# A change to a kernel

A Trainium2 kernel in raw Bass. Each change is traced through the code before it is run; then its result is given, and at the end why.

## The inputs

From the reference program:

~~~python
D_MODEL = 1024
BATCH = 1
SEQ = 1024
DEPTH = 2
GRID_W = 64
CTX_LEN = 256
N_EVEN = (DEPTH + 1) // 2
N_ODD = DEPTH // 2
N_MOD = 6
EPS = 1e-6
POOL_WINDOWS = (2, 4, 8, 16)
N_POOL = 4
POOL_GROUP = 3 * D_MODEL // 16
POOL_WIDTH = N_POOL * POOL_GROUP
FOURIER_WIDTH = D_MODEL // 4
AB_WIDTH = POOL_WIDTH + FOURIER_WIDTH
HEAD_DIM = 64
N_Q_HEADS = D_MODEL // 128
N_KV_HEADS = N_Q_HEADS // 4
GQA_GROUP = N_Q_HEADS // N_KV_HEADS
WINDOW = 128
BLOCK = 128
ROPE_THETA = 10000.0
RWKV_HEADS = D_MODEL // 128
RWKV_WIDTH = RWKV_HEADS * HEAD_DIM
DECAY_LORA = 64
AAA_LORA = 64
GATE_LORA = 128
GN_EPS = 64e-5
ATT_WIDTH = N_Q_HEADS * HEAD_DIM
KV_WIDTH = N_KV_HEADS * HEAD_DIM
CD_SIZES = (ATT_WIDTH, KV_WIDTH, KV_WIDTH, 3 * RWKV_WIDTH, DECAY_LORA, AAA_LORA, GATE_LORA)
CD_WIDTH = 2560
CD_OUT = ATT_WIDTH + RWKV_WIDTH
D_FF = 2816
kernel_name = 'hybrid_pool_fourier_swa_rwkv7_dit'
~~~

The reference program's inputs, by name, type and shape:

~~~text
x: float32 [1, 1024, 1024]
c: float32 [1, 1024]
ctx: float32 [1, 256, 1024]
c_ctx: float32 [1024]
ada_w: float32 [2, 1024, 6144]
ada_b: float32 [2, 6144]
norm1: float32 [2, 1024]
norm2: float32 [2, 1024]
ffn_up: float32 [2, 1024, 5632]
ffn_conv: float32 [2, 3, 5632]
ffn_down: float32 [2, 2816, 1024]
ab_w_in: float32 [1, 1024, 1024]
pool_w: float32 [1, 4, 192, 192]
pool_scale: float32 [1, 768]
fourier_w: float32 [1, 256, 256]
ab_w_out: float32 [1, 1024, 1024]
cd_w_in: float32 [1, 1024, 2560]
q_norm: float32 [1, 64]
k_norm: float32 [1, 64]
attn_sink: float32 [1, 8]
rwkv_conv: float32 [1, 3, 1536]
rwkv_w0: float32 [1, 2, 512]
rwkv_w2: float32 [1, 2, 64, 512]
rwkv_a0: float32 [1, 2, 512]
rwkv_a2: float32 [1, 2, 64, 512]
rwkv_k_k: float32 [1, 512]
rwkv_k_a: float32 [1, 512]
rwkv_r_k: float32 [1, 8, 64]
rwkv_lnx_w: float32 [1, 512]
rwkv_lnx_b: float32 [1, 512]
rwkv_g_up: float32 [1, 128, 512]
cd_w_out: float32 [1, 1024, 1024]
~~~

## The kernel

This version passes the check below. Parts that the changes do not touch are left out, as marked.

~~~python
import numpy as np
import concourse.bass as bass
from concourse import mybir
ALU = mybir.AluOpType
ACT = mybir.ActivationFunctionType
AX = mybir.AxisListType
F32 = mybir.dt.float32
F32R = mybir.dt.float32r
P = 128
D = 1024
KT = D // P
SEQ = 1024
CTX = 256
NT = SEQ + CTX
# ... lines 15 to 18 left out
GROUPS = FT // 2
# ... lines 20 to 27 left out
    def __init__(self, eng, sem, base=0):
        self.eng, self.sem, self.n, self.base = eng, sem, 0, base
# ... lines 30 to 33 left out
class Kernel:
    def __init__(self, nc, a, out):
# ... lines 36 to 65 left out
        self.ps = nc.psum_tensor("ps", [P, 2, 4, 512], F32).__enter__()
    def place(self, name, shape, dt, at=None):
# ... lines 68 to 72 left out
    def sem(self, name):
        sem = self.nc.alloc_semaphore(name)
        self.sems.append(sem)
        return sem
# ... lines 77 to 80 left out
    def S(self, name):
# ... lines 82 to 94 left out
        self.K, self.dram, self.nblk = K, dram, nblk
# ... lines 96 to 108 left out
        K = self.K
# ... lines 110 to 116 left out
    mm = None
    w = slice(sub * P, (sub + 1) * P)
    for n, (wt, x) in enumerate([(K.whi, xhi), (K.whi, xlo), (K.wlo, xhi)]):
        for c, (at, width) in enumerate(cols):
# ... lines 121 to 123 left out
def bank_cols(K, slot, cols=COLS):
# ... lines 125 to 131 left out
        mm = pe.matmul(bank[32 * j:32 * j + 32, :], K.cond[:, k, :], piece[:, i * 512:(i + 1) * 512],
                       start=k == 0, stop=k == KT - 1)
# ... lines 134 to 136 left out
        mm = pe.transpose(bank[:, b * P:(b + 1) * P], row[:, b * P:(b + 1) * P], K.eye[:, :])
# ... lines 138 to 145 left out
def gains_of(dve, K, n):
    part = 1 if n % 2 == 0 else 4
    g = K.S("norm").rearrange("p (n k) -> p n k", n=4)
    for c in range(2):
        ins = dve.scalar_tensor_tensor(K.gs[:, n, :, c], K.mod[:, n // 2, part * KT:(part + 1) * KT, c],
                                       1.0, g[:, n, :], ALU.add, ALU.mult)
    return ins
class NormStream:
# ... lines 154 to 157 left out
        self.K, self.n = K, n
        tag = f"ns{n}"
        self.acc = K.place(f"{tag}_acc", [P, NT], F32, at=at)
        self.sq = K.place(f"{tag}_sq", [P, 2, NT], F32, at=at + 5120)
# ... lines 162 to 167 left out
    def bank(self, c):
        return self.K.ps[:, c % 2, 3, :]
# ... lines 170 to 179 left out
        K = self.K
# ... lines 181 to 190 left out
        at, w, _ = self.CHUNKS[c]
# ... lines 192 to 199 left out
        at, w, _ = self.CHUNKS[c]
# ... lines 201 to 204 left out
        at, w, _ = self.CHUNKS[c]
# ... lines 206 to 209 left out
        at, w, _ = self.CHUNKS[c]
# ... lines 211 to 217 left out
        at, w, _ = self.CHUNKS[c]
# ... lines 219 to 229 left out
        at, w, _ = self.CHUNKS[c]
# ... lines 231 to 243 left out
        at, w, _ = self.CHUNKS[c]
# ... lines 245 to 249 left out
        at, w, _ = self.CHUNKS[c]
# ... lines 251 to 262 left out
        mm = pe.matmul(K.ps[:, slot, c, 0:width], wt[:, s, w], x[:, k, at:at + width],
                       start=start and n == 0, stop=stop and n == 2)
    return mm
class TokenNorm(NormStream):
    def __init__(self, K, n, n_chunks, added, t_at=None):
        self.K, self.n, self.added = K, n, added
# ... lines 269 to 272 left out
        self.sq = K.place(f"{tag}_sq", [P, 2, 512], F32, at=K.t_at + 2048)
# ... lines 274 to 280 left out
        at, w, _ = self.CHUNKS[c]
# ... lines 282 to 290 left out
    def dve_acc(self, dve, c, m):
# ... lines 292 to 296 left out
        dve.tensor_tensor(acc, acc, self.sq[:, m % 2, 0:w], ALU.add).then_inc(self.acc_done, 1)
# ... lines 298 to 318 left out
def start_phase(K):
    nc, a = K.nc, K.a
    K.za = K.place("za", [P, 6, PW], F32, at=K.s_at)
    K.zb = K.place("zb", [P, 2, NT], F32, at=K.s_at + 4 * 6 * PW)
# ... lines 323 to 340 left out
    with nc.Block() as block:
# ... lines 342 to 466 left out
        def _(dve):
# ... lines 468 to 491 left out
            dve.tensor_tensor(K.eye2[:, :], K.eye[:, 0:64], K.eye[:, 64:128], ALU.add).then_inc(gains, 1)
# ... lines 493 to 497 left out
def add_gated(dve, K, layer, part, m, slot, segs):
    for c, (at, n) in enumerate(segs):
        ins = dve.scalar_tensor_tensor(K.h[:, m, at:at + n], bank_cols(K, slot)[:, at:at + n],
                                       K.part(layer, part, m, c), K.h[:, m, at:at + n], ALU.mult, ALU.add)
    return ins
class OutProduct:
    def __init__(self, K, tag, dram, layer, n_chunks, y_dram):
        self.K, self.dram, self.layer, self.y_dram = K, dram, layer, y_dram
# ... lines 506 to 518 left out
        K = self.K
# ... lines 520 to 523 left out
        at = SEQ + (k % 2) * P
        return (K.uhi, K.ulo)[part][:, 4 * (m - 3 - self.n_side) + k // 2, at:at + P]
    def block(self, part, m):
        K = self.K
# ... lines 528 to 542 left out
    def divide(self, pool):
        K = self.K
        for m in range(KT):
# ... lines 546 to 548 left out
            pool.tensor_tensor(hi, raw, K.zero[:, 0:1].rearrange("p (a b) -> p a b", a=1).to_broadcast([P, 4, 256]),
                               ALU.add).then_inc(self.hi_done, 1)
# ... lines 551 to 553 left out
        at, w, _ = self.chunks[c]
# ... lines 555 to 559 left out
        K = self.K
        at, w, _ = self.chunks[c]
# ... lines 562 to 565 left out
        K = self.K
        at, w, _ = self.chunks[c]
# ... lines 568 to 586 left out
    def dve(self, dve):
        K, norm = self.K, self.norm
# ... lines 589 to 591 left out
        for c, (at, w, cond) in enumerate(self.chunks):
            for m in range(KT):
# ... lines 594 to 596 left out
                dve.scalar_tensor_tensor(K.h[:, m, at:at + w], K.ps[:, m % 2, c, 0:w], K.part(self.layer, 2, m, cond),
                                         K.h[:, m, at:at + w], ALU.mult, ALU.add).then_inc(self.added, 1)
# ... lines 599 to 629 left out
    for at, n in segs:
# ... lines 631 to 640 left out
        self.K = K
# ... lines 642 to 675 left out
        K, W, norm = self.K, self.W, self.norm
        for c, (at, w) in enumerate(COLS[:2]):
# ... lines 678 to 700 left out
        K, norm, st, rc = self.K, self.norm, self.st, self.K.S("rconv")
# ... lines 702 to 747 left out
        K, norm, st, rc = self.K, self.norm, self.st, self.K.S("rconv")
# ... lines 749 to 758 left out
def ffn_phase(K, tag, dram, layer, cols, segs, y_dram=None, out=None):
# ... lines 760 to 764 left out
    G = GROUPS
# ... lines 766 to 779 left out
        at = tap0 + t * 44 + (q % 2) * FT + q // 2 + 2 * g
# ... lines 781 to 798 left out
    with nc.Block() as block:
        @block.sync
        def _(sp):
# ... lines 802 to 809 left out
            else:
                sp.wait_ge(W.split, 6 * G)
                nxt.W.load(sp)
        @block.gpsimd
        def _(pool):
# ... lines 815 to 837 left out
            def down_end():
                pool.wait_ge(up_done, 4 * G)
# ... lines 840 to 849 left out
        def _(pe):
# ... lines 851 to 901 left out
            def down_end():
                pe.wait_ge(W.split, 6 * G)
                pe.wait_ge(act_ready, 2 * G)
                for c, (at, width, _) in enumerate(chunks):
                    for m in range(KT):
                        if c == 0 and m < 2:
                            pe.wait_ge(added, 8 * (G - 1) + m - 1)
# ... lines 909 to 944 left out
        def _(dve):
            per_conv = 2 * len(segs) - 1
            per_group = 2 * (2 * per_conv + 2)
            def activation(own, g, par, f):
                dve.wait_ge(conv_done, 4 * g + 2 * f + 2)
                dve.wait_ge(silu_done, 2 * g + f + 1)
                own.link(dve.tensor_tensor(cv[:, 1, 0:n_tok], cv[:, 1, 0:n_tok], cv[:, 0, 0:n_tok], ALU.mult))
                if not is_early(g) and f == 0:
                    dve.wait_ge(down_done, 8 * (g - 1))
                own.link(dve.tensor_copy(K.act_hi[:, par, f, 0:n_tok], cv[:, 1, 0:n_tok]))
                dve.tensor_tensor(K.act_lo[:, par, f, 0:n_tok], cv[:, 1, 0:n_tok],
                                  K.act_hi[:, par, f, 0:n_tok], ALU.subtract).then_inc(act_ready, 1)
# ... lines 957 to 965 left out
            def down(g, par):
                for m in range(KT):
                    dve.wait_ge(down_done, 8 * g + m + 1)
                    if m == 1:
                        h = K.h[:, m, 0:SEQ].rearrange("p (b c) -> p b c", b=2)
                        ins = dve.scalar_tensor_tensor(h, K.ps[:, :, 3, :], K.part(layer, 5, m, 0), h, ALU.mult, ALU.add)
                        if ctx:
                            h = K.h[:, m, SEQ:NT]
                            ins = dve.scalar_tensor_tensor(h, K.ps[:, 1, 2, 0:CTX], K.part(layer, 5, m, 1), h, ALU.mult,
                                                           ALU.add)
                        ins.then_inc(added, 1)
# ... lines 977 to 980 left out
            def down_end():
                for c, (at, w, cond) in enumerate(chunks):
                    for m in range(KT):
# ... lines 984 to 986 left out
                        dve.scalar_tensor_tensor(K.h[:, m, at:at + w], K.ps[:, m % 2, c, 0:w], K.part(layer, 5, m, cond),
                                                 K.h[:, m, at:at + w], ALU.mult, ALU.add).then_inc(end_added, 1)
# ... lines 989 to 995 left out
def pool_fourier_phase(K):
# ... lines 997 to 1003 left out
    G = K.place("dft_g", [P, 2, 512], F32, at=K.u_at + 26624)
# ... lines 1005 to 1017 left out
    yb_done, dve_own, pooled, ya_done, y_out, y_hi, y_split = [
        K.sem(f"mix_{x}") for x in ("yb", "dve_own", "pooled", "ya", "y_out", "y_hi", "y_split")]
# ... lines 1020 to 1034 left out
    with nc.Block() as block:
# ... lines 1036 to 1054 left out
        def _(pe):
# ... lines 1056 to 1068 left out
            def turn(quad, bank):
                pe.wait_ge(row_out, quad - 2)
                ada_turn(pe, K, bank, row).then_inc(turned, 1)
# ... lines 1072 to 1121 left out
            for half in range(2):
                for o, ins in outs:
                    m = 3 * half + o
                    pe.wait_ge(y_out, max(2, m + 1))
# ... lines 1126 to 1142 left out
        def _(act):
            act.wait_ge(g_done, 1)
            act.copy(G[:, :, :], K.ps[:, 0, 0:2, :]).then_inc(g_out, 1)
# ... lines 1146 to 1155 left out
            for n, m in enumerate(order):
# ... lines 1157 to 1162 left out
                if m >= 6:
                    act.copy(even[:, m - 6, :], K.ps[:, 0, 2 * (m - 6), :])
                    act.copy(yt[:, HALF:HALF + 1], K.ps[:, 1, m - 6, CTX:CTX + 1])
                    act.copy(yt[:, SEQ:NT], K.ps[:, 1, m - 6, 0:CTX]).then_inc(y_out, 1)
                else:
                    act.activation(yt[:, :], bank_cols(K, m % 2), ACT.Identity,
                                   scale=K.S("pool_scale")[:, m:m + 1]).then_inc(y_out, 1)
# ... lines 1170 to 1172 left out
        def _(dve):
# ... lines 1174 to 1200 left out
            for n, m in enumerate(order):
# ... lines 1202 to 1209 left out
                dve.wait_ge(y_out, n + 1)
# ... lines 1211 to 1222 left out
def attention_phase(K, g):
    nc, a = K.nc, K.a
    NB = SEQ // P
    at = [K.u_at]
# ... lines 1227 to 1237 left out
    sq = K.place("att_sq", [P, 3, NT], F32, at=K.w_at)
# ... lines 1239 to 1260 left out
    S = lambda n: K.sem("att_" + n)
    sq_done, summed, root_done, rms_done, rms_spread, normed, turned, cos_done, roped, dve_own = [
        S(x) for x in ("sq", "sum", "root", "rms", "rms_spread", "normed", "turned", "cos", "roped",
                       "dve_own")]
# ... lines 1265 to 1267 left out
        S(x) for x in ("vt", "vt_out", "ones", "consts", "hi", "lo_pool", "lo_dve", "q_factor")]
    scored, maxed, neg_done, neg_turned, neg_spread, keyed, exp_done, es_done = [
        S(x) for x in ("scored", "maxed", "neg", "neg_turned", "neg_spread", "keyed", "exp", "sink_exp")]
    pv_done, scaled, y_turned, y_out, stored = [S(x) for x in ("pv", "scaled", "y_turned", "y_out", "stored")]
# ... lines 1272 to 1285 left out
    with nc.Block() as block:
        @block.sync
        def _(sp):
# ... lines 1289 to 1296 left out
            sp.wait_ge(y_out, NB)
# ... lines 1298 to 1327 left out
        def _(pe):
# ... lines 1329 to 1407 left out
            def turn_out(i):
                pe.wait_ge(scaled, i + 1)
                if i >= 1:
                    pe.wait_ge(y_out, i)
# ... lines 1412 to 1426 left out
            for i in range(NB):
# ... lines 1428 to 1430 left out
                if i >= 3:
                    pe.wait_ge(y_out, i - 2)
# ... lines 1433 to 1452 left out
        def _(act):
            def square(x, n):
                act.wait_ge(k_in if x == 2 else q_in[x], 32 if x == 2 else 16)
                act.activation(sq[:, x, 0:n], X[:, x, 0:n], ACT.Square).then_inc(sq_done, 1)
            def root(i, x, n):
                act.wait_ge(summed, i + 1)
                sums = K.ps[:, 1, 0, 2 * col0[x]:2 * (col0[x] + n)].rearrange("p (t h) -> p t h", h=2)
# ... lines 1460 to 1478 left out
            def out(i):
                act.wait_ge(y_turned, i + 1)
                act.copy(yo[:, :, i * P:(i + 1) * P],
                         yT_ps.rearrange("p (x c) -> p x c", x=2)).then_inc(y_out, 1)
# ... lines 1483 to 1499 left out
        def _(dve):
# ... lines 1501 to 1521 left out
            for j in range(ROT):
# ... lines 1523 to 1533 left out
                dve.tensor_tensor(X[:, x, c:c + w], t1[:, j % 2, 0, 0:w], t1[:, j % 2, 1, 0:w],
                                  ALU.add).then_inc(roped, 1)
# ... lines 1536 to 1596 left out
CL = 64
NC = NT // CL
NL = SEQ // CL
TOK = NT // P
DECAY = float(np.exp(-0.5))
PAIRS = 4
TILES = PAIRS * TOK
RGROUPS = TILES // 2
LV = 5
NS = 3
GAP = 5
STAGES = 5 + 2 * LV
GN_EPS = 64e-5
class Rwkv:
    def __init__(self, K):
        self.K = K
        self.at, self.low = K.u_at, K.w_at
        keep, low = self.keep, self.low_keep
# ... lines 1615 to 1626 left out
        self.G = keep("G", [P, 2, NC, CL])
        self.HP = keep("HP", [P, 2, NC, CL])
        self.Q = keep("Q", [P, 2, SEQ])
        self.Y = keep("Y", [P, SEQ])
        self.bonus = keep("bonus", [P, 2, SEQ])
        self.gate = keep("gate", [P, 2, SEQ])
        self.pend = keep("pend", [P, 2, 2, NC])
        self.S = keep("S", [P, 2, 2, CL])
# ... lines 1635 to 1642 left out
        self.cx = keep("cx", [P, 2, 256])
        self.e1 = keep("e1", [P, 2, 256])
        self.kk = keep("kk", [P, 256])
# ... lines 1646 to 1652 stand in the diff
        self.level = keep("level", [P, 7, CL])
        self.mats = keep("mats", [P, PAIRS, 3, P])
        self.vec = keep("vec", [P, PAIRS, 10])
        self.der = keep("der", [P, PAIRS, 6])
# ... lines 1657 to 1663 left out
    def keep(self, name, shape):
        t = self.K.place("rw_" + name, shape, F32, at=self.at)
        self.at += -(-4 * int(np.prod(shape[1:])) // 32) * 32
        assert self.at <= self.K.s_end, (name, self.at - self.K.s_end)
        return t
# ... lines 1669 to 1673 left out
def rwkv_phase(K):
    nc, a = K.nc, K.a
    R = Rwkv(K)
    TS, AZ, M, PX, TW, XT0, XT, X = R.TS, R.AZ, R.M, R.PX, R.TW, R.XT0, R.XT, R.X
    def sems(name, n=NS):
        return [K.sem(f"rw_{name}{s}") for s in range(n)]
    turned, tm_out, pairs, masked, xt0_out, crossed, m_out = [sems(n) for n in (
        "turned", "tm_out", "pairs", "masked", "xt0_out", "crossed", "m_out")]
    p_done, p_out, sq_done, xt_out, w_done, w_out, o_done, o_out, y_out = [sems(n) for n in (
        "p_done", "p_out", "sq_done", "xt_out", "w_done", "w_out", "o_done", "o_out", "y_out")]
    kwa_in, r_in, gl_in = [sems(n, 2) for n in ("kwa_in", "r_in", "gl_in")]
    v_in = sems("v_in", 3)
# ... lines 1686 to 1696 stand in the diff
    ORDER = [[8, 9] + list(range(8)), [9, 8] + list(range(7, -1, -1))]
    def token_tile(i):
        return ORDER[i // TOK % 2][i % TOK]
# ... lines 1700 to 1704 left out
        return group_cols(g) < SEQ
    def latents_upto(g):
        return sum(latent_group(x) for x in range(g + 1))
# ... lines 1708 to 1714 stand in the diff
    def follow(k):
        i, e = (k - 16) // GAP, (k - 16) % GAP
        return (i // TOK, 2 * (i % TOK) + e // 2) if k >= 16 and i < TILES and e in (0, 2) else None
    def trail(k):
        if k >= 5 * TILES + 10:
            n = k - 5 * TILES - 6
            return (PAIRS - 1, n) if n < NC else None
        i, e = (k - 1) // GAP - TOK, (k - 1) % GAP
        return (i // TOK, 2 * (i % TOK) + e // 2) if i >= 0 and e in (0, 2) and i % TOK < (2 if i // TOK == PAIRS - 1 else TOK) else None
    def tail_slot(p, j):
        return 5 * TILES + 10 + 4 * j if p == PAIRS - 1 else 50 * (p + 1) + 10 * j + 9
# ... lines 1726 to 1732 stand in the diff
        return (j - 1 if p % 2 else 4 - j) * 256
    def tails_before(p, j):
        return 4 * p + j - 1
# ... lines 1736 to 1741 left out
    def b1_job(k):
        g, r = prep(k)
        if g is not None and (r == SPREAD or r == BONUS and latent_group(g)):
# ... lines 1745 to 1752 stand in the diff
        for age in range(NS):
            x = tile_at(k, age)
            if x is not None and 3 <= x[1] < 3 + 2 * LV and x[1] % 2:
# ... lines 1756 to 1758 left out
    def z_at(k):
        return any(x is not None and x[1] == ZSTEP for x in [tile_at(k, age) for age in range(NS)])
    def uses_b2(k):
        g, r = prep(k)
        return g is not None and (r in LORA or r == SUMS or r == GATE and latent_group(g)) or tail_at(k, 1) is not None
    def direction(which, p):
        return p % 2 if which == 0 else 1 - p % 2
    B1_USED, B2_USED = {}, {}
    for k in range(FIRST, LAST):
        B1_USED[k] = sum(uses_b1(x) for x in range(FIRST, k))
# ... lines 1769 to 1789 left out
        return b1_after(slot_of(g, BONUS))
    def gate_read(g):
        while not latent_group(g):
            g -= 1
# ... lines 1794 to 1800 stand in the diff
        return b2_after(tail_step(n, 1))
    def scale_read(n):
        return b1_after(tail_step(n, 2))
    AGES = "NMO"
    BETA, KAPPA, VALUE, BR, KA, KR = 0, 4, 8, 10, 14, 18
    def at(kind, h, d):
        return kind + 2 * d + h
# ... lines 1808 to 1814 stand in the diff
        return K.ps[:, s // 2, 2 * (s % 2) + b, :]
    def banks(s):
        return K.ps[:, s // 2, 2 * (s % 2):2 * (s % 2) + 2, :]
# ... lines 1818 to 1820 left out
    def over_heads(m):
        return m.rearrange("p (o d) c -> p o d c", o=1).to_broadcast([P, 2, 2, CL])
    def both_ways(x):
        return x.rearrange("p (o c) -> p o c", o=1).to_broadcast([P, 2, 256])
    def y_turns(s, turn):
        return sum(latent(token_tile(i)) for i in range(s, s + NS * turn, NS))
    SIDE = [slice(0, 64), slice(64, 128)]
    with nc.Block() as engines:
        @engines.sync
        def _(sp):
            sp.dma_start(R.mats[:, :, :, :], a["rw_mats"]).then_inc(const_in, 16)
            sp.dma_start(R.vec[:, :, :], a["rw_vec"]).then_inc(const_in, 16)
# ... lines 1833 to 1851 left out
            for g in range(RGROUPS):
                if g + 2 < RGROUPS:
                    sp.wait_ge(be_done, g + 1)
# ... lines 1855 to 1858 left out
                if g + 3 < RGROUPS:
                    i = 2 * g + 1
                    sp.wait_ge(turned[i % NS], i // NS + 1)
                    sp.wait_ge(be_done, g + 1)
                    if latent_group(g):
                        sp.wait_ge(b1_read, bonus_read(g))
                    load_v(g + 3)
                if g >= 7 and g - 7 < 20:
                    p, j = (g - 7) // 5, (g - 7) % 5 + 1
                    if j < 5:
                        sp.wait_ge(fin, tails_before(p, j) + 1)
# ... lines 1870 to 1872 left out
            while done < 4 * PAIRS:
                p, j = done // 4, done % 4 + 1
                if done == 4 * PAIRS - 4:
                    i = TILES - 1
                    sp.wait_ge(o_out[i % NS], i // NS + 1)
                    sp.wait_ge(o_done[(i - 1) % NS], (i - 1) // NS + 1)
                    for x in range(4):
                        sp.dma_start(K.y_early[:, x, :], K.y[x]).then_inc(y_early_in, 16)
                sp.wait_ge(fin, done + 1)
# ... lines 1882 to 1884 left out
            for x in range(2):
                sp.wait_ge(stored[x], 16 * 2 * PAIRS)
            sp.wait_ge(y_early_in, 64)
        @engines.gpsimd
        def _(pool):
# ... lines 1890 to 1897 left out
            pool.memset(R.one[:, 0, 0::CL], 0.0).then_inc(one_set, 1)
            pool.memset(R.one[:, 1, CL - 1::CL], 0.0).then_inc(one_set, 1)
            pool.wait_ge(const_in, 32)
            pool.tensor_scalar(R.der[:, :, 0:4], R.vec[:, :, 0:4], 0.5, 0.0, ALU.mult, ALU.add).then_inc(halves, 1)
            pool.tensor_scalar(R.der[:, :, 4:5], R.vec[:, :, 5:6], 0.5, 0.0, ALU.mult, ALU.add).then_inc(halves, 1)
            pool.tensor_scalar(R.der[:, :, 5:6], R.vec[:, :, 5:6], -0.5, 1.0, ALU.mult, ALU.add).then_inc(halves, 1)
            for k in range(FIRST, LAST):
# ... lines 1905 to 1909 left out
                if t is not None:
                    n = tails_before(*t)
                    pool.wait_ge(b2_read, var_read(n))
                    pool.tensor_tensor(R.inv_v[:, :], R.sv[:, :], R.expo[:, :], ALU.pow).then_inc(inv_v_done, 1)
        @engines.tensor
        def _(pe):
# ... lines 1916 to 1926 left out
            def background(k):
                g, r = prep(k)
                if uses_b1(k):
                    pe.wait_ge(b1_read, B1_USED[k])
                    if lora_before(k) is not None:
                        pe.wait_ge(b2_read, b2_after(lora_before(k)))
                    for which, p, n in scans(k):
                        d = direction(which, p)
                        c, t = chunk(n, d), ORDER[d][n // 2]
                        if n == 1:
                            pe.wait_ge(s_init, STARTS[which, p])
                        i = TOK * p + ORDER[p % 2].index(t)
                        pe.wait_ge(o_out[i % NS], i // NS + 1)
                        if n < NC - 1:
                            for q in SIDE:
                                mm = pe.matmul(B1[q, which * 64:which * 64 + 64], R.G[q, d, c, :], R.S[q, which, n % 2, :],
                                               start=True, stop=True)
                        if latent(t):
                            for q in SIDE:
                                mm = pe.matmul(B1[q, 128 + which * 64:192 + which * 64], R.S[q, which, n % 2, :],
                                               R.Q[q, d, c * CL:(c + 1) * CL], start=True, stop=True)
                    if g is not None and r == SPREAD:
                        pe.wait_ge(inv_done, g + 1)
                        mm = spread(R.inv)
                    if g is not None and r == BONUS and latent_group(g):
                        pe.wait_ge(bp_done, latents_upto(g))
                        mm = head_sums(R.bp)
# ... lines 1954 to 1965 stand in the diff
                    pe.wait_ge(b2_read, b2_rows(k))
                    if g is not None and r in LORA:
                        way = LORA.index(r)
                        pe.wait_ge(kwa_in[g % 2], 32 * (g // 2 + 1))
                        pe.wait_ge(const_in, 32)
                        pe.wait_ge(b1_read, B1_USED[k])
                        for part, side in ((0, 0), (1, 1), (0, 1), (1, 0)):
                            to = (B2[:, 0:256], B1[:, 256:512])[part]
                            mm = pe.matmul(to[SIDE[side], :], R.mats[SIDE[part], g // 5, way, 64 * side:64 * side + 64],
                                           R.wal[SIDE[part], g % 2, :], start=True, stop=True)
                    if g is not None and r == SUMS:
                        pe.wait_ge(kk2_done, g + 1)
                        pe.wait_ge(one_set, 8)
                        for tl in range(2):
                            mm = pe.matmul(B2[:, 2 * tl:2 * tl + 2], R.kk2[:, tl * P:(tl + 1) * P], R.heads[:, :],
                                           start=True, stop=True)
                    t = tail_at(k, 1)
                    if t is not None:
                        pe.wait_ge(squared, tails_before(*t) + 1)
                        for tl in range(2):
                            mm = pe.matmul(B2[:, 8 + 2 * tl:10 + 2 * tl], R.sq[:, tl * P:(tl + 1) * P], R.heads[:, :],
                                           start=True, stop=True)
                    if g is not None and r == GATE and latent_group(g):
                        n = sum(1 for x in range(g % 2, g + 1, 2) if latent_group(x))
                        pe.wait_ge(gl_in[g % 2], 16 * n)
                        mm = pe.matmul(B2[:, 0:256], R.mats[:, g // 5, 2, :], R.gl[:, g % 2, :], start=True, stop=True)
                    mm.then_inc(b2_ready, 1)
            def tile_step(k, age):
# ... lines 1994 to 2000 left out
                if n == 0:
                    if turn:
                        pe.wait_ge(o_out[s], turn)
                        pe.wait_ge(y_out[s], y_turns(s, turn))
                    pe.wait_ge(be_done, g + 1)
# ... lines 2006 to 2076 left out
                else:
                    pe.wait_ge(w_out[s], turn + 1)
                    for d in range(2):
# ... lines 2080 to 2088 left out
                        for c, hp in both:
                            mm = pe.matmul(bank(s, c)[HALF[hp], 256 + d * CL:256 + (d + 1) * CL],
                                           TS[HALF[c], s, at(BETA, hp, d), :], TW[HALF[c], s, 2 * hp + d, 64:128],
                                           start=False, stop=True)
                    if latent(t):
                        for d in range(2):
                            for c, hp in both:
                                pe.matmul(bank(s, c)[HALF[hp], 384:448], TS[HALF[c], s, VALUE + hp, :],
                                          TS[HALF[c], s, at(KR, hp, d), :], start=d == 0, stop=False)
                            for c, hp in both:
# ... lines 2099 to 2105 stand in the diff
                            tile_step(k, AGES.index(what))
                    elif what == "b":
# ... lines 2108 to 2113 stand in the diff
                g, r = prep(k)
                if g is not None and r == 0:
                    p = g // 5
# ... lines 2117 to 2119 left out
                    if g:
                        act.wait_ge(inv_done, g)
                        act.wait_ge(cx_done, g)
                        act.wait_ge(be_done, g)
                    act.activation(R.kk2[:, :], R.k_in[:, g % 2, :], ACT.Square, scale=R.vec[:, p, 4:5]).then_inc(kk2_done, 1)
            def lora(k):
                g, r = prep(k)
                if g is not None and r in LORA:
# ... lines 2128 to 2130 left out
                    if g:
                        act.wait_ge(cx_done, g)
                        act.wait_ge(be_done, g)
# ... lines 2134 to 2139 left out
            def sums(k):
                g, r = prep(k)
                t = tail_at(k, 1)
                if g is not None and r == SUMS or t is not None:
                    act.wait_ge(b2_ready, b2_after(k))
                    if t is not None:
                        n = tails_before(*t)
                        act.wait_ge(one_set, 8)
                        if n:
                            act.wait_ge(inv_v_done, n)
                        ins = act.activation(R.sv[:, :], B2[:, 8:12], ACT.Identity, bias=R.geps[:, 0:1], scale=1.0 / 64)
                    if g is not None and r == SUMS:
                        ins = act.activation(R.ss[:, :], B2[:, 0:4], ACT.Identity, bias=K.epsc[:, 0:1])
                    ins.then_inc(b2_read, 1)
# ... lines 2154 to 2175 left out
            def gates(k):
                g, r = prep(k)
                if g is not None and r == GATE and latent_group(g):
# ... lines 2179 to 2181 left out
                    if p >= 2:
                        act.wait_ge(fin, tails_before(p - 2, 4) + 1)
                    act.copy(R.gate[:, p % 2, at:at + 256], B2[:, 0:256]).then_inc(b2_read, 1)
            def centred(k):
                t = tail_at(k, 0)
# ... lines 2187 to 2193 stand in the diff
                b0, b1 = bank(s, 0), bank(s, 1)
                if n == 0:
                    act.wait_ge(turned[s], turn + 1)
# ... lines 2197 to 2203 left out
                elif 3 < n < 3 + 2 * LV:
# ... lines 2205 to 2208 left out
                    if n == ZSTEP:
                        act.wait_ge(b2_ready, B2_USED[k] + 1)
                        act.copy(AZ[:, s, :, 64:128], B2[:, 0:256].rearrange("p (u c) -> p u c", c=CL)).then_inc(b2_read, 1)
# ... lines 2212 to 2214 left out
                elif n == 4 + 2 * LV and latent(t):
                    act.wait_ge(o_out[s], turn + 1)
                    p = i // TOK
                    if p:
                        j = i % TOK // 2
                        if j:
# ... lines 2221 to 2227 stand in the diff
                            tile_step(k, AGES.index(what))
                    elif what == "q":
                        squares(k)
                    elif what == "l":
                        lora(k)
                    elif what == "s":
                        sums(k)
                    elif what == "k":
                        keys(k)
                    elif what == "d":
                        decays(k)
                    elif what == "g":
# ... lines 2240 to 2245 stand in the diff
            for x in (M, XT0):
                ins = dve.tensor_copy(x[:, :, :, :].rearrange("p s u c -> p (s u) c"), eye)
            ins.then_inc(eyes, 1)
            def background(k):
                g, r = prep(k)
                for which, x in ((0, follow(k)), (1, trail(k))):
                    if x is not None and x[1] == 0:
                        d = direction(which, x[0])
                        i = TOK * x[0] + ORDER[x[0] % 2].index(ORDER[d][0])
                        dve.wait_ge(o_out[i % NS], i // NS + 1)
                        dve.wait_ge(b1_read, B1_USED[k])
                        dve.tensor_copy(R.S[:, which, 1, :], R.HP[:, d, chunk(0, d), :]).then_inc(s_init, 1)
                if not uses_b1(k):
                    return
                dve.wait_ge(b1_read, B1_USED[k])
                dve.wait_ge(b1_ready, B1_USED[k] + 1)
                for which, p, n in scans(k):
                    d = direction(which, p)
                    c, t = chunk(n, d), ORDER[d][n // 2]
                    i = TOK * p + ORDER[p % 2].index(t)
                    if n < NC - 1:
                        dve.wait_ge(o_out[i % NS], i // NS + 1)
                        ins = dve.scalar_tensor_tensor(R.S[:, which, (n + 1) % 2, :], B1[:, which * 64:which * 64 + 64],
                                                 R.pend[:, p % 2, d, c:c + 1], R.HP[:, d, c, :], ALU.mult, ALU.add)
                for which, p, n in scans(k):
                    d = direction(which, p)
                    c, t = chunk(n, d), ORDER[d][n // 2]
                    i = TOK * p + ORDER[p % 2].index(t)
                    if latent(t):
# ... lines 2275 to 2283 stand in the diff
                                                   ALU.mult)
                if g is not None and r == BONUS and latent_group(g):
                    at = group_cols(g)
                    dve.wait_ge(v_in[g % 3], 16 * (g // 3 + 1))
                    ins = dve.tensor_tensor(R.bonus[:, g // 5 % 2, at:at + 256], b, R.v[:, g % 3, :], ALU.mult)
                t = tail_at(k, 0)
                if t is not None:
                    at = tail_cols(*t)
# ... lines 2292 to 2305 stand in the diff
                    return
                p, n = t[0], tails_before(*t)
                at = tail_cols(*t)
                z = R.z[:, n % 2, :]
                dve.wait_ge(b1_read, scale_read(n))
                dve.scalar_tensor_tensor(z, z, R.vec[:, p, 8:9], R.bonus[:, p % 2, at:at + 256], ALU.add,
                                         ALU.add).then_inc(shifted, 1)
                dve.wait_ge(shifted, n + 1)
                dve.wait_ge(b2_read, gate_read(5 * p + t[1]))
                dve.tensor_tensor(z, z, R.gate[:, p % 2, at:at + 256], ALU.mult).then_inc(fin, 1)
            def prepare(k):
# ... lines 2317 to 2320 left out
                if r in (2, 3):
# ... lines 2322 to 2324 left out
                    if g:
                        dve.wait_ge(be_done, g)
                    way = slice(None, None, -1 if d else 1)
                    dve.tensor_tensor_scan(R.c[:, d, way], R.one[:, d, way], R.sg[:, d, way], 0.0, ALU.mult,
                                           ALU.add).then_inc(c_done, 1)
# ... lines 2330 to 2334 left out
                if r == 4:
                    dve.wait_ge(b1_read, spread_read(g))
# ... lines 2337 to 2340 left out
                if r == 5:
                    dve.wait_ge(e_done, 3 * g + 1)
                    if g >= 3:
                        i = 2 * (g - 3) + 1
                        for x in (i - 1, i):
                            dve.wait_ge(o_out[x % NS], x // NS + 1)
# ... lines 2347 to 2351 left out
                if r == 6:
# ... lines 2353 to 2355 left out
                    if latent_group(g):
                        n = latents_upto(g)
                        dve.tensor_tensor(R.bp[:, :], R.km[:, 0, :], R.km[:, 1, :], ALU.add).then_inc(sum_done, 1)
# ... lines 2359 to 2361 left out
                if r == 7:
                    dve.wait_ge(akk_done, g + 1)
                    dve.scalar_tensor_tensor(R.beta[:, g % 3], R.ta[:, :, :], -0.5, R.c[:, :, :], ALU.mult,
                                             ALU.mult).then_inc(be_done, 1)
            def tile_step(k, age):
# ... lines 2367 to 2369 left out
                if n == 1:
                    dve.wait_ge(pairs[s], turn + 1)
                    dve.wait_ge(tail_in, 32)
                    dve.tensor_tensor(TS[:, s, BR:BR + 12, :].rearrange("p (q h) c -> p h q c", h=2),
                                      banks(s)[:, :, 128:512].rearrange("p h (q c) -> p h q c", c=CL),
                                      R.mask[:, :, :, :].rearrange("p (o k) d c -> p o (k d) c", o=1)
                                      .to_broadcast([P, 2, 6, CL]), ALU.mult).then_inc(masked[s], 1)
# ... lines 2377 to 2383 left out
                elif 3 <= n < 3 + 2 * LV and n % 2 == 1:
                    j = (n - 3) // 2
                    dve.wait_ge(p_done[s], LV * turn + j + 1)
                    dve.tensor_tensor(PX[:, s].rearrange("p (b h) c -> p b h c", b=2),
                                      banks(s)[:, :, 0:128].rearrange("p b (h c) -> p b h c", h=2),
                                      R.level[:, 2 + j, :].rearrange("p (o q c) -> p o q c", o=1, q=1)
                                      .to_broadcast([P, 2, 2, CL]), ALU.mult).then_inc(p_out[s], 1)
                elif n == 4 + 2 * LV:
# ... lines 2392 to 2396 left out
                    dve.tensor_tensor(R.G[:, :, c0:c0 + 2, :], gq[:, :, :, 0:64],
                                      K.eye2[:, :].rearrange("p (o q c) -> p o q c", o=1, q=1)
                                      .to_broadcast([P, 2, 2, 64]), ALU.add)
                    ins = dve.tensor_tensor(R.HP[:, :, c0:c0 + 2, :], hp,
                                            R.pend[:, p % 2, :, c0:c0 + 2].rearrange("p d (c o) -> p d c o", o=1)
                                            .to_broadcast([P, 2, 2, 64]), ALU.mult)
                    if latent(t):
                        ins = dve.tensor_tensor(
                            R.Q[:, :, t * P:(t + 1) * P].rearrange("p d (c x) -> p d c x", c=2),
# ... lines 2406 to 2412 stand in the diff
                            tile_step(k, AGES.index(what))
                    elif what == "b":
                        background(k)
                    elif what == "p":
# ... lines 2417 to 2422 stand in the diff
    with nc.Block() as block:
        @block.sync
        def _(sp):
# ... lines 2426 to 2430 left out
    K = Kernel(nc, a, out)
    K.z = nc.dram_tensor("z_scratch", (ZT, P, NT), F32, kind="Internal").ap()
    K.y = nc.dram_tensor("y_scratch", (KT, P, SEQ), F32, kind="Internal").ap()
# ... lines 2434 to 2545 left out
        before = src < dst if way == 0 else src > dst
# ... lines 2547 to 2577 left out
~~~

## The check

Each version is built for the chip and then run in the instruction-level simulator with its race detector on. The run must end, and the outputs must be finite and agree with the reference within bounds. A version can fail by a data race, a semaphore race, a deadlock, NaN or inf, wrong values, a read of memory that it has not written, or a refusal by the build. The simulator fills memory that was never written with NaN and refuses most reads of bytes that still belong to an earlier tile. The race detector takes semaphore waits and drains, with what follows from them, as order. Queue order serves between TensorE's matmuls and transposes, except in the row-tile case below; on another engine it does not order a compute instruction's write after an earlier compute instruction's read, whatever the distance. It also counts as data races, when nothing orders them, two engines on one PSUM bank and 32-partition quadrant, reads included; two matmuls from different row tiles of one tiling mode into one bank and quadrant; and two Pool instructions in which different Q7 cores both read or both write the same 16 partitions, the cores being counted from each operand's start partition. A wait on an engine's compute instruction covers its earlier compute instructions. Most reads of SBUF or PSUM bytes last written under another tensor's name are refused, padding included.

## Change 1, to the kernel above

~~~diff
--- before.py
+++ after.py
@@ -1646,7 +1646,7 @@
         self.km = keep("km", [P, 2, 256])
         self.bp = keep("bp", [P, 256])
         self.one = keep("one", [P, 2, 256])
-        self.yc = keep("yc", [P, 256])
+        self.yc = keep("yc", [P, 2, 256])
         self.sq = keep("sq", [P, 256])
         self.z = keep("z", [P, 2, 256])
         self.mask = keep("mask", [P, 3, 2, CL])
@@ -1686,11 +1686,11 @@
     stored = sems("stored", 2)
     (const_in, tail_in, eyes, one_set, halves, b1_ready, b1_read, b2_ready, b2_read, s_init, sg_done, kk2_done,
      c_done, cx_done, e_done, pend_done, x_done, km_done, inv_done, akk_done, scaled, sum_done, bp_done,
-     be_done, squared, inv_v_done, shifted, fin, y_early_in, y_added) = [K.sem("rw_" + n) for n in (
+     be_done, squared, inv_v_done, shifted, moved, move_out, read, read_out, fin, y_early_in) = [K.sem("rw_" + n) for n in (
          "const_in", "tail_in", "eyes", "one_set", "halves", "b1_ready", "b1_read", "b2_ready", "b2_read",
          "s_init", "sg_done", "kk2_done", "c_done", "cx_done", "e_done", "pend_done", "x_done", "km_done",
          "inv_done", "akk_done", "scaled", "sum_done", "bp_done", "be_done", "squared", "inv_v_done", "shifted",
-         "fin", "y_early_in", "y_added")]
+         "moved", "move_out", "read", "read_out", "fin", "y_early_in")]
     both = [(c, hp) for hp in range(2) for c in range(2)]
     HALF = [slice(0, 64), slice(64, 128)]
     HD = [(h, d) for h in range(2) for d in range(2)]
@@ -1708,7 +1708,7 @@
     def chunk(n, d):
         t = ORDER[d][n // 2]
         return 2 * t + (n % 2 if d == 0 else 1 - n % 2)
-    FIRST, LAST = -2 * GAP, 5 * TILES + 30
+    FIRST, DRAIN, LAST = -2 * GAP, 5 * TILES + 10, 5 * TILES + 33
     def tile_at(k, age):
         i = k // GAP - age
         return (i, k % GAP + GAP * age) if 0 <= i < TILES else None
@@ -1726,7 +1726,7 @@
     def tail_at(k, of):
         for p in range(PAIRS):
             for j in range(1, 5):
-                if tail_slot(p, j) + [0, (2, 1)[p == PAIRS - 1], (6, 3)[p == PAIRS - 1]][of] == k:
+                if tail_slot(p, j) + [0, 2, (6, 5)[p == PAIRS - 1]][of] == k:
                     return p, j
         return None
     def tail_cols(p, j):
@@ -1745,8 +1745,13 @@
             return True
         return tail_at(k, 0) is not None or tail_at(k, 2) is not None
     def scans(k):
-        return [(which, p, n) for which, x in ((0, follow(k)), (1, trail(k))) if x is not None
+        return [] if k >= DRAIN else [(which, p, n) for which, x in ((0, follow(k)), (1, trail(k))) if x is not None
                 for p, n in [x] if n >= 1]
+    def last_steps(k):
+        n = k - DRAIN
+        return ([(0, NC - 2 + n)] if n < 2 else []) + ([(1, 4 + n)] if 4 + n < NC else [])
+    LAST_STEPS = [x for k in range(DRAIN, LAST) for x in last_steps(k)]
+    LAST_MOVES = [x for x in LAST_STEPS if x[1] < NC - 1]
     def uses_b1(k):
         return bool(b1_job(k) or [x for x in scans(k) if x[2] < NC - 1 or latent(ORDER[direction(x[0], x[1])][x[2] // 2])])
     def turn_at(k):
@@ -1794,7 +1799,7 @@
         return b2_after(slot_of(g, GATE))
     def tail_step(n, of):
         k = tail_slot(n // 4, n % 4 + 1)
-        return k + [0, (2, 1)[n // 4 == PAIRS - 1], (6, 3)[n // 4 == PAIRS - 1]][of]
+        return k + [0, 2, (6, 5)[n // 4 == PAIRS - 1]][of]
     def centre_read(n):
         return b1_after(tail_step(n, 0))
     def var_read(n):
@@ -1808,7 +1813,6 @@
     PE_ORDER = ["ObMrN"] * 10
     ACT_ORDER = ["OMqlskdgcN"] * 10
     DVE_ORDER = ["ObMNpf"] * 10
-    TWICE = GAP * (TILES - 1) + 16
     STARTS = {x: n + 1 for n, x in enumerate(sorted([(w, p) for w in range(2) for p in range(PAIRS)],
                                                     key=lambda x: start_slot(*x)))}
     def bank(s, b):
@@ -1954,12 +1958,37 @@
                     t = tail_at(k, 0)
                     if t is not None:
                         at = tail_cols(*t)
+                        if k >= DRAIN:
+                            pe.wait_ge(read_out, LAST_STEPS.index((1, 4 * t[1] + 3)) + 1)
                         mm = head_sums(R.Y[:, at:at + 256])
                     t = tail_at(k, 2)
                     if t is not None:
                         pe.wait_ge(inv_v_done, tails_before(*t) + 1)
                         mm = spread(R.inv_v)
                     mm.then_inc(b1_ready, 1)
+            def last_scans(k):
+                if k == DRAIN:
+                    pe.wait_ge(b1_read, B1_USED[DRAIN])
+                    for i in range(TILES - NS, TILES):
+                        pe.wait_ge(o_out[i % NS], i // NS + 1)
+                        pe.wait_ge(y_out[i % NS], y_turns(i % NS, i // NS + 1))
+                for which, n in last_steps(k):
+                    d = direction(which, PAIRS - 1)
+                    c = chunk(n, d)
+                    x = LAST_STEPS.index((which, n))
+                    if (which, n - 1) in LAST_MOVES:
+                        pe.wait_ge(move_out, LAST_MOVES.index((which, n - 1)) + 1)
+                    if n < NC - 1:
+                        for q in SIDE:
+                            mm = pe.matmul(bank(2 - 2 * which, n % 2)[q, 0:64], R.G[q, d, c, :], R.S[q, which, n % 2, :],
+                                           start=True, stop=True)
+                        mm.then_inc(moved, 1)
+                    if (which, n - 1 - which) in LAST_STEPS:
+                        pe.wait_ge(read_out, LAST_STEPS.index((which, n - 1 - which)) + 1)
+                    for q in SIDE:
+                        mm = pe.matmul(bank(1, n % 2)[q, 0:64] if which else bank(2, 1)[q, 0:64], R.S[q, which, n % 2, :],
+                                       R.Q[q, d, c * CL:(c + 1) * CL], start=True, stop=True)
+                    mm.then_inc(read, 1)
             def rows(k):
                 g, r = prep(k)
                 if uses_b2(k):
@@ -2099,7 +2128,7 @@
                                 mm = pe.matmul(bank(s, c)[HALF[hp], 384:448], TW[HALF[c], s, 2 * hp + d, 64:128],
                                                TS[HALF[c], s, at(BR, hp, d), :], start=False, stop=d == 1)
                     mm.then_inc(o_done[s], 1)
-            for k in range(FIRST, LAST):
+            for k in range(FIRST, DRAIN):
                 for what in PE_ORDER[k % 10]:
                     if what in AGES:
                         if tile_at(k, AGES.index(what)) is not None:
@@ -2108,6 +2137,10 @@
                         background(k)
                     else:
                         rows(k)
+            for k in range(DRAIN, LAST):
+                last_scans(k)
+                background(k)
+                rows(k)
         @engines.scalar
         def _(act):
             def squares(k):
@@ -2187,7 +2220,7 @@
                 if t is not None:
                     n = tails_before(*t)
                     act.wait_ge(b1_read, centre_read(n))
-                    act.activation(R.sq[:, :], R.yc[:, :], ACT.Square).then_inc(squared, 1)
+                    act.activation(R.sq[:, :], R.yc[:, n % 2, :], ACT.Square).then_inc(squared, 1)
             def tile_step(k, age):
                 i, n = tile_at(k, age)
                 s, turn, t = i % NS, i // NS, token_tile(i)
@@ -2221,7 +2254,7 @@
                             act.wait_ge(b1_read, centre_read(tails_before(p - 1, j)))
                     act.copy(R.Y[:, t * P:(t + 1) * P].rearrange("p (c x) -> p c x", c=2),
                              banks(s)[:, :, 384:448]).then_inc(y_out[s], 1)
-            for k in range(FIRST, LAST):
+            for k in range(FIRST, DRAIN):
                 for what in ACT_ORDER[k % 10]:
                     if what in AGES:
                         if tile_at(k, AGES.index(what)) is not None:
@@ -2240,6 +2273,9 @@
                         gates(k)
                     else:
                         centred(k)
+            for k in range(DRAIN, LAST):
+                sums(k)
+                centred(k)
         @engines.vector
         def _(dve):
             eye = K.eye2[:, :].rearrange("p (o c) -> p o c", o=1).to_broadcast([P, NS * 4, CL])
@@ -2275,9 +2311,6 @@
                         dve.wait_ge(y_out[i % NS], y_turns(i % NS, i // NS + 1))
                         y = R.Y[:, c * CL:(c + 1) * CL]
                         ins = dve.tensor_tensor(y, y, B1[:, 128 + which * 64:192 + which * 64], ALU.add)
-                        if k == TWICE and which == 0:
-                            ins.then_inc(y_added, 1)
-                            dve.wait_ge(y_added, 1)
                 b = B1[:, 256:512]
                 if g is not None and r == SPREAD:
                     ins = dve.scalar_tensor_tensor(R.kk[:, :], R.k_in[:, g % 2, :], R.vec[:, g // 5, 4:5], b, ALU.mult,
@@ -2292,14 +2325,32 @@
                     n = tails_before(*t)
                     if n:
                         dve.wait_ge(squared, n)
-                    ins = dve.scalar_tensor_tensor(R.yc[:, :], b, -1.0 / 64, R.Y[:, at:at + 256], ALU.mult, ALU.add)
+                    if k >= DRAIN:
+                        dve.wait_ge(read_out, LAST_STEPS.index((1, 4 * t[1] + 3)) + 1)
+                    ins = dve.scalar_tensor_tensor(R.yc[:, n % 2, :], b, -1.0 / 64, R.Y[:, at:at + 256], ALU.mult, ALU.add)
                 t = tail_at(k, 2)
                 if t is not None:
                     p, n = t[0], tails_before(*t)
                     if n >= 2:
                         dve.wait_ge(stored[n % 2], 16 * (n // 2))
-                    ins = dve.scalar_tensor_tensor(R.z[:, n % 2, :], R.yc[:, :], R.vec[:, p, 7:8], b, ALU.mult, ALU.mult)
+                    ins = dve.scalar_tensor_tensor(R.z[:, n % 2, :], R.yc[:, n % 2, :], R.vec[:, p, 7:8], b, ALU.mult, ALU.mult)
                 ins.then_inc(b1_read, 1)
+            def last_scans(k):
+                for which, n in last_steps(k):
+                    d = direction(which, PAIRS - 1)
+                    c = chunk(n, d)
+                    x = LAST_STEPS.index((which, n))
+                    if n < NC - 1:
+                        at = LAST_MOVES.index((which, n))
+                        dve.wait_ge(moved, at + 1)
+                        dve.scalar_tensor_tensor(R.S[:, which, (n + 1) % 2, :], bank(2 - 2 * which, n % 2)[:, 0:64],
+                                                 R.pend[:, (PAIRS - 1) % 2, d, c:c + 1], R.HP[:, d, c, :], ALU.mult,
+                                                 ALU.add).then_inc(move_out, 1)
+                    dve.wait_ge(read, x + 1)
+                    dve.wait_ge(read_out, min(x, 3))
+                    y = R.Y[:, c * CL:(c + 1) * CL]
+                    dve.tensor_tensor(y, y, bank(1, n % 2)[:, 0:64] if which else bank(2, 1)[:, 0:64],
+                                      ALU.add).then_inc(read_out, 1)
             def finish(k):
                 t = tail_at(k, 2)
                 if t is None:
@@ -2406,7 +2457,7 @@
                             gq[:, :, :, 64:128],
                             R.ar[:, g % 3, t % 2, :, 1, :].rearrange("p d (c x) -> p d c x", c=2), ALU.add)
                     ins.then_inc(o_out[s], 1)
-            for k in range(FIRST, LAST):
+            for k in range(FIRST, DRAIN):
                 for what in DVE_ORDER[k % 10]:
                     if what in AGES:
                         if tile_at(k, AGES.index(what)) is not None:
@@ -2417,6 +2468,10 @@
                         prepare(k)
                     else:
                         finish(k)
+            for k in range(DRAIN, LAST):
+                last_scans(k)
+                background(k)
+                finish(k)
 def store_phase(K):
     nc = K.nc
     stored = K.sem("stored")
~~~

### Trace

1. The diff, hunk by hunk.
- `yc` becomes `[P, 2, 256]`, 1 KiB more per partition.
- Semaphore `y_added` goes; `moved, move_out, read, read_out` come.
- `DRAIN = 210`, `LAST = 233`; loops split at DRAIN.
- `tail_at` and `tail_step` for pair 3: offsets 1, 3 become 2, 5.
- `scans(k)` is empty from DRAIN; `last_steps`, `LAST_STEPS`, `LAST_MOVES` are added.
- `TWICE` and its DVE self-wait go.
- PE gets a `read_out` wait before `head_sums`, and `last_scans` using `bank(0..2, ·)`.
- ACT's square reads `yc[n % 2]`; its tail loop runs only `sums` and `centred`.
- DVE gets `yc[n % 2]`, a `read_out` wait before centring, `last_scans`, and a tail loop with `background` and `finish`.

2. Does the split lose or repeat a scan step? TILES = 40. `follow`: i=38 gives k=206, 208 (n=16, 17); i=39 would give k=211, 213 (n=18, 19). `trail` for pair 3 below 210: k=201, 203, 206, 208 (n=0..3). `last_steps`: k=210 gives (0,18),(1,4); k=211 gives (0,19),(1,5); k=212 gives (1,6); k=225 gives (1,19). Each step occurs once. The S initialisation in DVE `background` needs n == 0, which does not occur at or after 210.

3. Is any tile stage dropped? At k=209, age 2, tile 41-2=39 is at stage 14 = 4+2*LV, the last. `tile_at(210, 2)` gives 40, out of range. Stages end at 209. The group stages feed those tiles, so they precede them; the body of `prep` is left out.

4. Indices. LAST_STEPS: (0,18)=0, (1,4)=1, (0,19)=2, (1,5)=3, then (1,n)=n-2 up to (1,19)=17. LAST_MOVES: (0,18)=0, (1,n)=n-3 for n=4..18. PE and DVE both walk `last_steps(k)` in that order, so each semaphore counts in list order and has one incrementing engine.

5. First trips. PE at 210 waits for `b1_read` at B1_USED[210] (every B1 use before it, with the S writes of k=208), for `o_out` of tiles 37, 38, 39, and for `y_out` of the same. `y_turns(0, 14)` sums over 0,3,..,39, which is reachable since ACT copies tile 39 at k=209. PE then moves (0,18), reads (0,18), moves (1,4), reads (1,4). At 211, (0,19) waits `move_out >= 1` and `read_out >= 1`; (1,5) waits `move_out >= 2`. At 212, (1,6) waits `move_out >= 3`, and `read_out >= 2` for (1,4). DVE supplies each from an earlier step, needing only matmuls already issued.

6. Do PSUM banks clash? With `bank(s,b) = ps[s//2, 2*(s%2)+b]`: which=0 move ps[1,0], which=0 read ps[1,1], which=1 moves ps[0,0]/ps[0,1], which=1 reads ps[0,2]/ps[0,3]. Move (1,n) reuses the bank of (1,n-2), but waits for `move_out` of (1,n-1), a later DVE instruction. Read (1,n) waits for `read_out` of (1,n-2). Read (0,19) waits for (0,18). B1 and B2 are defined on left-out lines; six banks hold the three tile slots, so only ps[1,2] and ps[1,3] remain for them. Old slot readers are covered by `o_out` and `y_out`. The two SIDE matmuls write different quadrants, so the two row tiles of one such pair never meet in one quadrant. Each start flag clears only its own bank and quadrants, by the Trainium skill's PSUM page, and nothing accumulates across these steps. This closes.

7. Can DVE overwrite S while PE still reads it? Step n writes S[(n+1)%2], last read by move and read of n-1. DVE waits `moved` for step n, and PE issued that move after read n-1; the wait covers PE's earlier instructions. For (0,18), the reads of n=17 are also earlier on PE. The next PE move waits `move_out`, which also covers its read of the same S half. Closed by `dve.wait_ge(moved, at + 1)`.

8. HP, pend, G and Q: which=1 steps use chunks 0..15, tiles 0..7, whose writes precede tile 39's `o_out`. PE waits for that, and DVE inherits it through `moved` and `read`. So the missing direct `o_out` wait in DVE `last_scans` is harmless.

9. Does removing `y_added` expose a double add? Chunk 1 gets (0,18) at x=0 and (1,5) at x=3; chunk 0 gets (1,4) at x=1 and (0,19) at x=2. `dve.wait_ge(read_out, min(x, 3))` gives 3 at x=3 and 2 at x=2, covering both. From x=4 the chunks are 2 and up, last added in `background` by k=208 (n=17 is chunk 2). Those adds are covered by `b1_read`, waited on by PE at 210, then `read`. Below 210 both directions never share a chunk in one slot: at 206 and 208 `follow` is on latent chunks, while `trail` has n=2, 3 in context tile 9.

10. Centring: tails 214, 218, 222, 226 take columns (j-1)*256. j=1 needs chunks 0..3, the last being (1,7), index 5, so `read_out >= 6`; DVE produces it at 213. j=4 needs (1,19), index 17, produced at 225. Both PE `head_sums` and DVE centring have the wait. No later Y write touches a centred block.

11. Offsets: squares sums at 216, 220, 224, 228; scaling at 219, 223, 227, 231, all below 233. Centre n+1 (218) now comes before scale n (219), so one `yc` would be overwritten; parity n % 2 separates them. Centre n=14 at 222 rewrites the half that scale n=12 read at 219: DVE's own queue does not order that, but `dve.wait_ge(b1_read, B1_USED[k])` counts 219. The ACT square of it is covered by `squared >= n`. For earlier pairs scaling is at +6 and the next centre at +10.

12. Other single buffers. `sq`: ACT rewrites it at 218 after `sums(216)` waited on `b2_ready`, raised after PE read it. `inv_v`: Pool rewrites it for 220 after `b2_read` of slot 220, which follows PE `rows(220)`, issued after the spread at 219. `sv` waits `inv_v_done >= n`. `z` keeps its `stored` wait.

13. Deadlock in the tail? At 219 PE's spread waits for Pool, which needs `sums(216)`, which needs PE `rows(216)`; all earlier. DVE at 214 runs `last_scans` before centring, and PE issues (1,8) before `head_sums`. No cycle.

14. Legality: the new DVE operations take one PSUM input at partition 0 with SBUF others; the matmuls keep operand shapes and stay in one bank. The 1 KiB against `self.at <= self.K.s_end` cannot be summed from printed lines; likewise the semaphore total (+3) and the place of `y_early`, whose load begins after tile 39's `o_out` and so beside the same G, HP, Q, S and Y as before.

15. No fault was found. The riskiest new access is the second add into chunk 1 by (1,5), closed by `dve.wait_ge(read_out, min(x, 3))`. What remains is the unseen space margin. The forecast is a pass.

Verdict before the run: it passes the check (chance of passing: 87 in 100).

### Result

The version passed the check.

## Why change 1 passed

A near version failed with a data race:

~~~text
PsumBankConflict: PSUM bank conflict (core 0): DVE READ(ps) and the earlier PE WRITE(ps) both use PSUM bank 4, partitions 0-31, and nothing orders them: the earlier instruction is PE instruction #16623 and engine DVE is only synchronized with PE instructions through #16622.
Prior Instruction I-20172 :  PE Matmult out=[dt.float32@ps_set+2112:[[4096, 64], [1, 64]]] in=[dt.float32@rw_Q_10008_set+1088:[[2048, 64], [1, 64]], dt.float32@rw_S_10013_set:[[256, 64], [1, 64]]] start_tensor_calc=True stop_tensor_calc=True tile_size=(64, 64) tile_position=(0, 0) 
[cut]
~~~

From that version to this one:

~~~diff
--- before.py
+++ after.py
@@ -1814,5 +1814,4 @@
     ACT_ORDER = ["OMqlskdgcN"] * 10
     DVE_ORDER = ["ObMNpf"] * 10
-    TWICE = GAP * (TILES - 1) + 16
     STARTS = {x: n + 1 for n, x in enumerate(sorted([(w, p) for w in range(2) for p in range(PAIRS)],
                                                     key=lambda x: start_slot(*x)))}
@@ -1985,8 +1984,8 @@
                                            start=True, stop=True)
                         mm.then_inc(moved, 1)
-                    if (which, n - 2) in LAST_STEPS:
-                        pe.wait_ge(read_out, LAST_STEPS.index((which, n - 2)) + 1)
+                    if (which, n - 1 - which) in LAST_STEPS:
+                        pe.wait_ge(read_out, LAST_STEPS.index((which, n - 1 - which)) + 1)
                     for q in SIDE:
-                        mm = pe.matmul(bank(1, n % 2)[q, 0:64] if which else bank(2, n % 2)[q, 64:128], R.S[q, which, n % 2, :],
+                        mm = pe.matmul(bank(1, n % 2)[q, 0:64] if which else bank(2, 1)[q, 0:64], R.S[q, which, n % 2, :],
                                        R.Q[q, d, c * CL:(c + 1) * CL], start=True, stop=True)
                     mm.then_inc(read, 1)
@@ -2351,5 +2350,5 @@
                     dve.wait_ge(read_out, min(x, 3))
                     y = R.Y[:, c * CL:(c + 1) * CL]
-                    dve.tensor_tensor(y, y, bank(1, n % 2)[:, 0:64] if which else bank(2, n % 2)[:, 64:128],
+                    dve.tensor_tensor(y, y, bank(1, n % 2)[:, 0:64] if which else bank(2, 1)[:, 0:64],
                                       ALU.add).then_inc(read_out, 1)
             def finish(k):
~~~

The easiest break is which=0 step 18, at k = 210. PE writes its move into `bank(2 - 2 * which, n % 2)[q, 0:64]`, which is `bank(2, 0)`, PSUM bank 4, and increments `moved`. DVE waits only for that and reads bank 4. Meanwhile PE goes straight on to the read matmul of the same step, with no wait in between.

In the near version that matmul went to `bank(2, n % 2)[q, 64:128]`: other columns, but again bank 4. The message fits: output offset 2112 = 4*512 + 64, `rw_Q` offset 1088 = 1024 + 64 (d = 1, chunk 1), and DVE synchronized through #16622 while the write is #16623.

`bank(2, 1)[q, 0:64]` moves the product to bank 5. Steps 18 and 19 now share bank 5, so the wait had to change too: `(which, n - 1 - which)` makes step 19 wait for `read_out` of step 18. The old `n - 2` would have found no entry there. For which=1, moves use banks 0 and 1 and reads banks 2 and 3; the same expression still gives n - 2, the step that last used the bank.

The deciding rule is the check's and the Trainium skill's PSUM page: engines are kept apart by bank and quadrant, not by column.

On a chip. No chip run of this version is shown, and a pass in the simulator leaves that open.

The trace in hindsight. The forecast was right. Step 6 decided it: it laid out banks 4 and 5 for which=0 and banks 0 to 3 for which=1, and found `read_out` of step 18 ahead of read 19. Step 6 did not spell out the pair that failed nearby, DVE reading the move while PE writes the read of the same step, though its bank list separates them. Step 15 ranked the double add into chunk 1 as riskiest; its order holds, but the near failure was the bank.

Step 6's placing of B1 and B2 was inferred from left-out lines, and step 14 left open the SBUF space, the semaphore total and the place of `y_early`. The pass settles these for the check.

To carry over. When a change gives matmul results new PSUM places, list the bank and quadrant of each result and check that every matmul issued after the awaited one, while the other engine reads, goes to another bank or another quadrant. Where two steps are put into one bank, recheck the distance of the reuse wait.
